# A change to a kernel

A Trainium2 kernel in Tile. Each change is traced through the code before it is run; then its result is given, and at the end why.

## The inputs

From the reference program:

~~~python
D_MODEL = 1024
BATCH = 1
SEQ = 512
DEPTH = 1
DEC_BATCH = 1
DEC_SEQ = 32
PAST_LEN = 1024
CHUNK = 64
D_HEAD = 64
H_A = 6
H_B = 6
H_M = 4
D_A = H_A * D_HEAD
D_B = H_B * D_HEAD
D_M = H_M * D_HEAD
D_MIX = D_A + D_B + D_M
A_LEFT_CHUNKS = 8
A_WINDOW = A_LEFT_CHUNKS * CHUNK
REL_CLIP = 256
H_IDX = 8
D_IDX = 32
TOPK_MAX = 256
N_MEM = 256
Q_BLOCK = 128
ROPE_THETA = 10000.0
EPS = 1e-6
ATTN_SCALE = D_HEAD ** -0.5
COL_SIZES = (D_A, D_A, D_A, D_A, D_B, D_B, D_B, D_B, D_M, D_M, H_IDX * D_IDX, D_IDX, H_IDX)
IN_COLS = sum(COL_SIZES)
kernel_name = 'hymba_chunk_band_dsa_memory_step'
_drawn_inputs = setup_inputs
def setup_inputs(seed: int = 0) -> dict:
    key = jax.random.key(seed)
    ks = jax.random.split(key, 18)
    nrm = lambda k, shape, scale=1.0: jax.random.normal(k, shape, jnp.float32) * scale
    a_rows = min(A_WINDOW, PAST_LEN)
    return {
        'x_prompt': nrm(ks[0], (BATCH, SEQ, D_MODEL)),
        'x_sample': nrm(ks[1], (DEC_BATCH, DEC_SEQ, D_MODEL)),
        'mem_prompt': nrm(ks[2], (BATCH, N_MEM, D_MODEL)),
        'cache_a_k': nrm(ks[3], (DEPTH, DEC_BATCH, a_rows, H_A, D_HEAD)),
        'cache_a_v': nrm(ks[4], (DEPTH, DEC_BATCH, a_rows, H_A, D_HEAD)),
        'cache_b_k': nrm(ks[5], (DEPTH, DEC_BATCH, PAST_LEN, H_B, D_HEAD)),
        'cache_b_v': nrm(ks[6], (DEPTH, DEC_BATCH, PAST_LEN, H_B, D_HEAD)),
        'cache_b_kidx': nrm(ks[7], (DEPTH, DEC_BATCH, PAST_LEN, D_IDX)),
        'cache_mem_k': nrm(ks[8], (DEPTH, DEC_BATCH, N_MEM, H_M, D_HEAD)),
        'cache_mem_v': nrm(ks[9], (DEPTH, DEC_BATCH, N_MEM, H_M, D_HEAD)),
        'norm_mix_g': 1.0 + nrm(ks[10], (DEPTH, D_MODEL), 0.02),
        'w_in': nrm(ks[11], (DEPTH, D_MODEL, IN_COLS), D_MODEL ** -0.5),
        'rel_bias_a': nrm(ks[12], (DEPTH, H_A, 2 * REL_CLIP + 1), 0.1),
        'norm_mem_g': 1.0 + nrm(ks[13], (DEPTH, D_MODEL), 0.02),
        'w_mem_kv': nrm(ks[14], (DEPTH, D_MODEL, 2 * D_M), D_MODEL ** -0.5),
        'w_out': nrm(ks[15], (DEPTH, D_MIX, D_MODEL), D_MIX ** -0.5),
        'norm_final_g': 1.0 + nrm(ks[16], (D_MODEL,), 0.02),
    }
def setup_inputs(seed=0):
    import zlib
    import numpy as np
    out = dict(_drawn_inputs(seed))
    spreads = {}
    factors = {'cache_a_k': 2.917,
     'norm_mix_g': 2.881,
     'rel_bias_a': 8.0,
     'norm_mem_g': 2.729,
     'norm_final_g': 2.857}
    for name, (base, spread) in spreads.items():
        noise = np.random.default_rng([zlib.crc32(name.encode()), seed]).standard_normal(out[name].shape)
        drawn = base * np.exp(spread * noise) if base else spread * noise
        out[name] = __import__('jax').numpy.asarray(drawn.astype(out[name].dtype))
    for name, factor in factors.items():
        out[name] = (out[name] * factor).astype(out[name].dtype)
    return out
~~~

## The kernel

This version passes the check below. Parts that the changes do not touch are left out, as marked.

~~~python
import heapq
from contextlib import ExitStack
import concourse.bass as bass
import concourse.tile as tile
from concourse import mybir
from concourse.masks import make_identity
from concourse._compat import with_exitstack
F32 = mybir.dt.float32
F32R = mybir.dt.float32r
BF16 = mybir.dt.bfloat16
AF = mybir.ActivationFunctionType
ALU = mybir.AluOpType
AX = mybir.AxisListType
PSUM = bass.MemoryType.PSUM
P = 128
S = 512
T = 32
N = S + T
D = 1024
NM = 256
PAST = 1024
NK = 8
NT = S // P
QA, KA, VA, GA, QB, KB, VB, GB, QM, GM, QI = 0, 384, 768, 1152, 1536, 1920, 2304, 2688, 3072, 3328, 3584
EPS = 1e-6
BIG = 1e30
TAKEN = -3e38
TOPK_P = 128
# ... lines 29 to 43 stand in the diff
        self.margin = 0.3
        self.time = 0.0
        self.window, self.busy, self.slow = 0.0, 0.0, True
        self.warm = None
    def cost(self, eng, op, outs, ins, kw):
# ... lines 49 to 53 left out
            if "tile_position" in kw:
# ... lines 55 to 143 left out
    def at(self, *tiles):
        return max(self.had(x) for x in tiles) + self.margin
    def idle(self, eng):
        return self.clk[eng.name]
    def soon(self):
        return self.now() + 0.25
    def spawn(self, gen):
        self.push(self.now(), gen)
# ... lines 152 to 171 left out
        for need in quanta:
            self.beside(max(self.had(x, "PE") for x in need))
    def wait(self, cond):
        while not cond():
            yield self.soon()
class Timed:
    def __init__(self, line, name, engine):
        self.line, self.name, self.engine = line, name, engine
    def __getattr__(self, op):
        fn = getattr(self.engine, op)
        def call(*args, **kw):
            out = kw["out"] if "out" in kw else args[0]
            outs = [out] + ([kw["accum_out"]] if "accum_out" in kw else [])
# ... lines 185 to 194 left out
class Slots:
    def __init__(self, line, pool):
        self.line, self.pool = line, pool
        self.names, self.bufs = {}, {}
    def tile(self, shape, dtype, tag=None, name=None, bufs=1):
        tag = tag or name
        free = self.free(tag)
        t = self.pool.tile(shape, dtype, tag=tag, name=name, bufs=bufs)
        self.bufs[tag] = bufs
        self.names.setdefault(tag, []).append(t.tensor.name)
        self.line.ready[t.tensor.name] = [(self.line.box(t), free, None)]
        self.line.used[t.tensor.name] = free
        return t
    def free(self, tag, k=1):
        names = self.names.get(tag, [])
        i = len(names) - self.bufs.get(tag, 1) + k - 1
        return self.line.used[names[i]] if 0 <= i < len(names) else 0.0
@with_exitstack
def hybrid_step(ctx: ExitStack, tc: tile.TileContext, a: dict):
    ctx.enter_context(tc.manual_schedule())
    nc = tc.nc
    line = Line()
    V, G, A, PE, DMA = (Timed(line, n, e) for n, e in (("DVE", nc.vector), ("POOL", nc.gpsimd), ("ACT", nc.scalar),
                                                       ("PE", nc.tensor), ("SP", nc.sync)))
    def pool(stack, name, side):
        return Slots(line, stack.enter_context(tc.tile_pool(name=name, bufs=1, side=side, reuse_waits="tile")))
    cp = pool(ctx, "cp", "left")
# ... lines 222 to 225 left out
    def bank():
        b = min(free_banks, key=lambda b: pp.free(f"b{b}"))
        free_banks.remove(b)
        t = pp.tile([P, 512], F32, tag=f"b{b}", name="bank")
        held[t.tensor.name] = b
        return t
    def give(*tiles):
        free_banks.extend(held.pop(t.tensor.name) for t in tiles)
    def room(k=1):
        yield from line.wait(lambda: len(free_banks) >= k)
        while True:
            t = sorted(pp.free(f"b{b}") for b in free_banks)[k - 1]
            if t <= line.now():
                return
            yield t
            yield from line.wait(lambda: len(free_banks) >= k)
# ... lines 242 to 244 left out
    ident = cp.tile([P, P], F32, name="ident")
    nhalf = cp.tile([P, 1], F32, name="nhalf")
    mb0 = cp.tile([P, P], F32, name="mb0")
    ka = cp.tile([P, NT, 384], F32, tag="ka", name="ka")
    va = cp.tile([P, NT, 384], F32, tag="va", name="va")
    queried, gates = [None] * 3, [None] * 3
    mk = cp.tile([P, 2, 256], F32, tag="mk", name="mk")
    mv = cp.tile([P, 2, 256], F32, tag="mv", name="mv")
    news = {}
    ysel = [None] + [cp.tile([P, P * (t + 1)], F32, name=f"ysel{t}") for t in range(1, NT)]
    ysS = cp.tile([P, PAST + T], F32, name="ysS")
# ... lines 256 to 258 left out
    normed = set()
    def either(out, in_):
        n = out.free_size()
        if line.clk["DVE"] + n / 960.0 <= line.clk["ACT"] + n / 1200.0:
            V.tensor_copy(out, in_)
        else:
            A.copy(out, in_)
    rate = {"DVE": 960.0, "ACT": 1200.0, "POOL": 480.0}
    def least(out, *engines):
        now = line.now()
        return min(engines, key=lambda e: max(line.clk[e.name], now) + out.free_size() / rate[e.name])
    def rounded(out, in_, scale=1.0):
        A.activation(out, in_, AF.Copy, scale=scale)
    def tsub(eng, out, in0, in1):
        eng.tensor_tensor(out, in0, in1, op=ALU.subtract)
    def f(t):
        return t.bitcast(F32)
    def scaled(out, in_, r):
        n = out.free_size()
        if line.clk["DVE"] + n / 960.0 <= line.clk["ACT"] + n / 1200.0:
            V.tensor_scalar(out, in_, r, None, op0=ALU.mult)
        else:
            A.activation(out, in_, AF.Copy, scale=r)
# ... lines 282 to 286 left out
    def store_new(dst, nm):
        def when():
            yield from line.wait(lambda: nm in news)
# ... lines 290 to 299 left out
    NATURAL = {"i": (QI, 296), "ka": (KA, 384), "va": (VA, 384), "kb": (KB, 384), "qb": (QB, 384), "vb": (VB, 384)}
    TURNED = {"qa": QA, "ga": GA, "qm": QM, "gm": GM, "gb": GB}
    for nm in ("i",) + EARLY + LATE:
        if nm in NATURAL:
            c0, n = NATURAL[nm]
            parties.append((nm, len(w_list), n))
            w_cols(w_in, c0, c0 + n)
        elif nm in ("mk", "mv"):
            c0 = 256 * (nm == "mv")
            w_cols(w_mem, c0, c0 + 256)
        else:
            c0 = TURNED[nm[:2]] + int(nm[2]) * P
            w_cols(w_in, c0, c0 + P, 4)
    n_in = len(w_list)
    for c0 in range(0, D, 256):
        w_cols(w_out, c0, c0 + 256, 3, 0, 3)
        w_cols(w_out, c0, c0 + 256, 2, 6, 8)
    for c0 in range(0, D, 256):
# ... lines 318 to 323 left out
    def w_load():
        party = {p + j for _, p, _ in parties for j in range(NK // 2)}
        for i, (w, k, nk, lo, hi) in enumerate(w_list):
            yield from line.wait(lambda: allowed[0] > i and len(split) > i - 4 and (i - 4 not in party or i - 4 in met))
# ... lines 328 to 331 left out
    def w_split():
        at = {}
        for i in range(len(w_list)):
            far = i >= n_in + 3 and i % 2
            yield from line.wait(lambda: len(raws) > i and (not far or wq))
            pw, n = (rp, 4) if i < 4 else (wq[0], 2) if far else (wp, 3)
            mine = at.setdefault(n, [])
            yield from line.wait(lambda: len(mine) < n or used["done"] > mine[-n])
# ... lines 340 to 353 left out
    def w_sample():
        for nm, i, n in parties:
            yield from line.wait(lambda: len(raws) > i + 1 and x_done[0] > 1)
# ... lines 357 to 359 left out
            for j in (0, 2):
                yield from line.wait(lambda: len(raws) > i + j + 1 and x_done[0] > j + 1)
# ... lines 362 to 367 left out
            if nm in ("kb", "vb"):
                yield from line.wait(lambda: 0 in over)
            out = (cp.tile([T, 384], F32, tag={"kb": "kaS", "vb": "vaS"}.get(nm, nm + "S"), name=nm + "S") if nm != "i"
                   else ix.tile([T, n], F32, name="zS"))
# ... lines 372 to 376 left out
            yield from line.wait(lambda: NT in normed)
# ... lines 378 to 395 left out
    def evict(acc, made, done, then, r0=None):
        for i in range(len(acc)):
            yield from line.wait(lambda: made[0] > i and (r0 is None or r0 + i in normed))
# ... lines 399 to 414 left out
    def group_t(done, then=None):
        H = N // 2
        acc = take(2)
        made = [0]
        line.spawn(evict(acc, made, lambda j, p: done(slice(j * H, (j + 1) * H), p[:, 0:H]), then))
        for c in range(2):
            wh, wl = w_next()
            for kk in range(4):
                k = 4 * c + kk
                yield wh, wl, xTh[c][:, kk, :], xTl[c][:, kk, :]
                for w, x, first, last in ((wh, xTh, k == 0, False), (wh, xTl, False, False), (wl, xTh, False, k == NK - 1)):
                    for j in range(2):
                        PE.matmul(acc[j][:, 0:H], w[:, kk, :], x[c][:, kk, j * H:(j + 1) * H], start=first, stop=last)
        made[0] = 2
# ... lines 429 to 433 left out
    rb = xp.tile([P, N], F32, name="rb")
# ... lines 435 to 444 left out
    def x_load():
        c = len(x_raw)
        yield from line.wait(lambda: x_done[0] > c - 3)
# ... lines 448 to 458 left out
        A.activation(h, raw, AF.Copy, scale=g)
        yield line.at(h) - 0.2
        V.scalar_tensor_tensor(l, raw, g, f(h), op0=ALU.mult, op1=ALU.subtract)
    def x_split():
        for c in range(NK // 2):
            yield from line.wait(lambda: len(x_raw) > c)
# ... lines 465 to 472 left out
    def m_split():
        for k in range(NK):
            yield from line.wait(lambda: len(m_raw) > k // 4)
# ... lines 476 to 479 left out
    def rows_load():
        i = len(rows_in)
        src = a["x_prompt"] if i < NT else a["x_sample"] if i == NT else a["mem_prompt"]
        r0 = i * P if i < NT else 0 if i == NT else (i - NT - 1) * P
        n = T if i == NT else P
        if i <= NT:
            yield from line.wait(lambda: len(normed) > i - 2)
            t = rp.tile([P, D], F32, tag="nat", name="nat", bufs=2)
        else:
            t = cp.tile([P, D], F32, tag=("rank", "gate0")[i - NT - 1], name="nat")
        DMA.dma_start(t[:n], src[r0:r0 + n, :])
        rows_in.append(t)
    def norms():
        for i in range(NT + 1 + NM // P):
            yield from line.wait(lambda: len(rows_in) > i)
# ... lines 495 to 504 left out
    def spread():
        yield from line.wait(lambda: NT in normed)
# ... lines 507 to 519 left out
    over = {}
    DMA.dma_start(gT[0], a["norm_mix_g"])
    line.until(lambda g=x_load(): next(g, 1) == 1)
# ... lines 523 to 525 left out
    idle = bank()
    def warm(until):
        fill, line.warm = line.warm, None
        while until - line.clk["PE"] > WARM:
            PE.matmul(idle[:, 0:P], ident, ident, start=True, stop=True)
        line.warm = fill
    line.warm = warm
# ... lines 533 to 535 left out
    def start():
        for what in START:
            if what == "w":
                allowed[0] += 1
                yield from line.wait(lambda: len(raws) >= allowed[0])
# ... lines 541 to 553 left out
    for nm in ("cos32", "sin32", "cos64", "sin64"):
# ... lines 555 to 557 left out
        ctab[nm + "S"] = tp.tile([T, d], F32, name=nm + "S")
    def load_tables(d):
# ... lines 560 to 562 left out
        def scale():
            for t in range(NT):
                yield from line.wait(lambda: t in normed)
# ... lines 566 to 572 left out
    def rope(out, src, rows, nh, d, cos, sin, eng=None):
# ... lines 574 to 579 left out
        V.tensor_tensor(o2, v2, sv, op=ALU.mult)
# ... lines 581 to 586 left out
    def i_done(t, acc):
# ... lines 588 to 593 left out
        yield from line.wait(lambda: t in normed)
# ... lines 595 to 613 left out
    line.warm = None
# ... lines 615 to 617 left out
    def index():
        nonlocal ip, identR
        yield from line.wait(lambda: len(indexed) == NT and NT in normed)
# ... lines 621 to 627 left out
    def stack4(dst, src, hi_slots, lo_slots):
        n = dst.shape[1]
        rows = dst.shape[0]
# ... lines 631 to 635 left out
    def stk(of, n=8):
# ... lines 637 to 644 left out
    def picks():
        for t in range(1, NT):
            yield from line.wait(lambda: scored_to[0] >= t)
# ... lines 648 to 653 left out
        yield from line.wait(lambda: "kb" in over and "qb" in over and "vb" in over)
# ... lines 655 to 699 left out
    def index_sample():
# ... lines 701 to 703 left out
        yield from line.wait(lambda: "i" in news)
# ... lines 705 to 735 left out
        for k0, n in ((0, 512), (512, 512), (1024, T)):
# ... lines 737 to 761 left out
            give(p)
        over["index_s"] = True
        line.spawn(sample_choice())
    I32 = mybir.dt.int32
# ... lines 766 to 777 stand in the diff
        V.memset(dig[0:T], 1)
        V.tensor_copy(digf, dig)
# ... lines 780 to 818 stand in the diff
        V.tensor_scalar(t, f(neg), -1.0, None, op0=ALU.mult)
        V.scalar_tensor_tensor(m, t, -1.0, t, op0=ALU.mult, op1=ALU.max)
        V.scalar_tensor_tensor(t, m, 1.1754944e-38, t, op0=ALU.is_ge, op1=ALU.mult)
        V.tensor_scalar(junkS, ysS, t, None, op0=ALU.is_gt, op1=ALU.add, accum_out=c)
        for i in range(2):
# ... lines 824 to 826 left out
            V.tensor_tensor_reduce(work, in0=work, in1=ys, scale=1.0, scalar=3e38, op0=ALU.add, op1=ALU.min,
                                   accum_out=(m, tr_)[i])
        V.tensor_tensor(m, m, tr_, op=ALU.min)
        V.tensor_scalar(c, c, float(TOPK_S), 1.0, op0=ALU.is_ge, op1=ALU.subtract)
        V.scalar_tensor_tensor(m, c, 3.4e38, m, op0=ALU.mult, op1=ALU.add)
        V.tensor_tensor(t, t, m, op=ALU.max)
        yield line.idle(V)
        V.tensor_scalar(junkS, ysS, t, None, op0=ALU.is_gt, op1=ALU.add, accum_out=c)
        V.tensor_scalar(need, c, -2.0, float(2 * TOPK_S - NKS) + 0.5, op0=ALU.mult, op1=ALU.add)
        G.iota(rank, pattern=[[-1, NKS]], base=2048, channel_multiplier=0, allow_small_or_imprecise_dtypes=True)
# ... lines 837 to 850 stand in the diff
        V.scalar_tensor_tensor(ysS, rank, cut, ysS, op0=ALU.is_le, op1=ALU.mult)
        over["choice"] = True
    line.spawn(index())
    def project(nm, dst, out_p, out_s):
        def done(t, acc):
            if nm in ("kb", "qb"):
                rope(dst[:, t, :].rearrange("p (h d) -> p h d", d=64), acc[:, 0:384], P, 6, 64,
                     ctab["cos64"][:, t, :], ctab["sin64"][:, t, :])
            else:
                scaled(dst[:, t, :], acc[:, 0:384], rs[:, t:t + 1])
        def finish():
            if out_p:
                store_rows(a[out_p], dst)
                store_new(a[out_s], nm)
            over[nm] = True
        return group_n(xTh, xTl, 384, NT, done, finish, 0, x_done)
# ... lines 867 to 881 stand in the diff
            V.scalar_tensor_tensor(qT[:, i, sl], p, -0.125, rb[:, sl], op0=ALU.mult, op1=ALU.mult)
        return group_t(done, lambda: over.update({nm: True}))
    def memory(nm, dst, out):
        def done(t, acc):
            scaled(dst[:, t, :], acc[:, 0:256], rs[:, NT + 1 + t:NT + 2 + t])
# ... lines 887 to 890 left out
    def projections(order):
        for nm in order:
            m = "abm".find(nm[1])
            if nm[0] in "qg" and nm != "qb" and gates[m] is None:
                line.until(lambda: NT + NM // P in normed and (m == 0 or m_done[0] == NK // 2))
                n = (3, 3, 2)[m]
                gates[m] = cp.tile([P, n, N], F32, tag=f"gate{m}", name="gate")
                if m != 1:
                    queried[m] = cp.tile([P, n, N], F32, tag=f"q{m}", name="queried")
# ... lines 900 to 906 left out
            else:
                of = f"new_{nm[1]}_{nm[0]}"
                line.run(project(nm, {"ka": ka, "va": va}.get(nm) or of_b[nm], None if nm == "qb" else of + "_p", of + "_s"))
    def sample(mix, nh, nb, kt, cv, qT, kn, vn, pts, zin):
# ... lines 911 to 913 left out
        if kn is not None:
            yield line.at(kn)
            yield from room()
            p = bank()
            for hp, k in enumerate(kt):
                PE.transpose(p[:, hp * T:(hp + 1) * T], kn[:, hp * P:(hp + 1) * P], ident[:T, :T])
# ... lines 920 to 926 stand in the diff
            hs = list(range(g0, min(g0 + 4, nh)))
            rows = T * len(hs)
            z = zin(g0, rows)
            yield line.at(z)
            if mix == 0:
                V.tensor_scalar(z[0:rows], z[0:rows], -1.0, None, op0=ALU.mult)
            st = cp.tile([P, 8], F32, tag="stS", name="stS", bufs=2)
            np_ = 0
            for k0 in range(0, nk, 512):
                n = min(512, nk - k0)
                yield from room()
# ... lines 938 to 949 stand in the diff
                    V.tensor_reduce(st[0:rows, 0:1], sc[0:rows, 0:n], axis=AX.X, op=ALU.min)
                    src = sc
                np_ += 1
            V.tensor_reduce(st[0:rows, 4:5], st[0:rows, 0:np_], axis=AX.X, op=ALU.min)
            yield line.at(st)
            A.activation(z[0:rows, 0:nk], src[0:rows, 0:nk], AF.Exp, scale=-1.0, bias=st[0:rows, 4:5],
                         accum_out=st[0:rows, 5:6])
# ... lines 957 to 963 left out
            for k0 in range(0, nk, 512):
# ... lines 965 to 971 left out
                pt = pts[k0 // 512]
# ... lines 973 to 982 left out
            for j0 in range(0, len(hs), 2):
                for pt, b, i, w in blocks:
                    for j in (j0, j0 + 1):
# ... lines 986 to 988 left out
                        PE.matmul(o_ps[64 * e:64 * e + 64, (h // 2) * T:(h // 2 + 1) * T], vv[0:w],
                                  pt[0:w, i * rows + T * j:i * rows + T * j + T], start=(b == 0),
                                  stop=(b * P + w == nk), tile_position=(0, 64 * e))
                yield line.soon()
# ... lines 993 to 1000 stand in the diff
        over[mix] = True
    def load_cache(tags, nb, src):
        out = []
        for i, tag in enumerate(tags):
            yield cp.free(tag)
            c = cp.tile([P, nb, src.shape[1]], F32, tag=tag, name="cache")
# ... lines 1007 to 1014 stand in the diff
        DMA.dma_start(kt[:, :, 0:S], a["cache_a_k"].rearrange("(m p) n -> p m n", p=P))
        t = cp.tile([P, 3 * S], F32, tag="qb", name="tmpA")
        z = t[:, 0:N]
        cav = yield from load_cache(("vb",), 4, a["cache_a_v"])
# ... lines 1019 to 1049 stand in the diff
    def split_k(src, w, sub):
        k = ap.tile([P, 2, S], F32R, tag="k", name="k")
        for e, r in enumerate(HEADS):
            rounded(k[r, e, 0:w], src[r])
        for e, r in enumerate(HEADS):
# ... lines 1055 to 1057 left out
    def split_q(src, scale, sub):
# ... lines 1059 to 1062 left out
        for e, r in enumerate(HEADS):
            yield line.at(q[r, e, :]) - 0.3
            if scale == 1.0:
                tsub(sub, l[r], src[r], f(q)[r, e, :])
            else:
                sub.scalar_tensor_tensor(l[r], src[r], scale, f(q)[r, e, :], op0=ALU.mult, op1=ALU.subtract)
            least(l[r], V, G).tensor_copy(q[HEADS[1 - e], e, :], f(q)[r, e, :])
# ... lines 1070 to 1075 stand in the diff
            PE.transpose(p[:, t * P:(t + 1) * P], nat[:, t, hp * P:(hp + 1) * P], ident)
        out = yield from then(p[:, 0:w], w)
        give(p)
        return out
# ... lines 1080 to 1088 stand in the diff
        c = slice(t * P, (t + 1) * P)
        for e in range(2):
# ... lines 1091 to 1103 stand in the diff
            self.q = self.needs = None
# ... lines 1105 to 1114 stand in the diff
    class Masked:
        def __init__(self, pair, t, subtrahend):
# ... lines 1117 to 1146 stand in the diff
                for e in range(2):
                    c = (2 * self.pair.hp + e) * 64
                    PE.matmul(o[64 * e:64 * e + 64, 0:P], self.pair.v()[:, b, c:c + 64],
                              pts[e][:, b * P:(b + 1) * P], start=(b == 0), stop=(b == last), tile_position=(0, 64 * e))
    class Memory(Masked):
# ... lines 1152 to 1199 stand in the diff
    def upto(n):
        return lambda: count["done"] >= n
# ... lines 1202 to 1216 stand in the diff
        units += [Masked(pair, t, lambda e, t, n, hp=hp: nbs[2 * hp + e][:, S - n:S]) for t in range(NT)]
    for hp in range(2):
        pair = Pair(2, hp, lambda hp=hp: both(split_q(queried[2][:, hp, 0:S], 1.0, G), keys_of(mk, hp)), lambda: mv)
        pair.needs = lambda hp=hp: f"qm{hp}" in over and "mk" in over and "mv" in over
        units += [Memory(pair, t, 2 + t % 3) for t in range(NT)]
    n_am = len(units)
    of_b = {}
    for hp in range(3):
        pair = Pair(1, hp, lambda hp=hp: both(turned_pair(of_b["qb"], hp, lambda p, w: split_q(p, -0.125, V)), keys_of(of_b["kb"], hp)),
                    lambda: of_b["vb"])
        pair.needs = lambda: "picks" in over
        units += [Masked(pair, t, lambda e, t, n: (mb0 if t == 0 else ysel[t])[:, 0:n]) for t in range(NT)]
    line.spawn(attention())
    projections(EARLY)
    line.until(lambda: 0 in over and 2 in over)
    of_b.update((nm, cp.tile([P, NT, 384], F32, tag=nm, name=nm)) for nm in ("kb", "qb", "vb"))
    projections(LATE)
# ... lines 1234 to 1240 stand in the diff
    oT[1] = (ob.tile([P, 3, S], F32R, name="oBh"), ob.tile([P, 3, S], F32R, name="oBl"))
    xr = [ob.tile([P, D], F32, name=f"xr{t}") for t in range(NT - 1)]
    xr += [cp.tile([P, D], F32, tag="gate2", name="xr3"), cp.tile([T, D], F32, tag="q2", name="xrS")]
    for t in range(NT):
        DMA.dma_start(xr[t], a["x_prompt"][t * P:(t + 1) * P, :])
# ... lines 1246 to 1253 stand in the diff
            kt.append(t)
        for m, t in enumerate(kt):
            DMA.dma_start(t[:, 0:PAST], a["cache_b_k"][m * P:(m + 1) * P, :])
        cbv = yield from load_cache(("gate0", "q0"), 4, a["cache_b_v"])
        yield from line.wait(lambda: "choice" in over and all(n in news for n in ("kb", "qb", "vb")))
        z2 = cp.tile([P, NKS], F32, tag="rank", name="z2")
        V.tensor_copy(z2[0:2 * T], ysS[0:2 * T])
        yield from room()
        qbS = sp.tile([P, 3, T], F32, name="qbS")
        p = bank()
        for hp in range(3):
# ... lines 1265 to 1272 stand in the diff
        ws = [w_next(1 + i) for i in range(len(parts))]
        for t in order:
            acc, = take(1)
            for i, ((m, k0, nk, p0, pn), (wh, wl)) in enumerate(zip(parts, ws)):
# ... lines 1277 to 1279 left out
                for k in range(nk):
                    st = k == 0 and (i == 0 or parts[i - 1][3] != p0)
# ... lines 1282 to 1297 left out
    for c0 in range(0, D, 256):
# ... lines 1299 to 1306 left out
    def settle(t, c0):
        rows = P if t < NT else T
        x = xr[t][:, c0:c0 + 512]
        s_ = ss[:rows, t, :]
# ... lines 1311 to 1326 left out
    for c0 in range(0, D, 512):
        line.run(out_part(((1, 3, 3, 0, 256), (1, 3, 3, 256, 256)), c0, 512, lambda t, c0=c0: line.spawn(settle(t, c0)),
                          (NT, 0, 1, 2, 3)))
# ... lines 1330 to 1341 left out
def _layout(inputs):
# ... lines 1343 to 1347 left out
    turned = {
# ... lines 1349 to 1352 left out
    arrays.update((n, np.ascontiguousarray(np.asarray(inputs[n]).reshape(s).T)) for n, s in turned.items())
# ... lines 1354 to 1385 left out
~~~

## The check

Each version is built for the chip and then run in the instruction-level simulator with its race detector on. The run must end, and the outputs must be finite and agree with the reference within bounds. A version can fail by a data race, a semaphore race, a deadlock, NaN or inf, wrong values, a read of memory that it has not written, or a refusal by the build. The simulator fills memory that was never written with NaN and refuses most reads of bytes that still belong to an earlier tile. Tile gives a tile its slot at its first write; tiles of one tag take their slots in the order in which the code first writes them, while other ready work may be reordered; a deadlock over slots is found when the kernel is built.

## Change 1, to the kernel above

~~~diff
--- before.py
+++ after.py
@@ -29,15 +29,16 @@
 TOPK_S = 256
 WV = (0, 2)
 START = "wxwxwxwtwwrrrrwwrmmrr"
+LAG = 0.2
 WARM = 0.7
-EARLY = ("ka", "va", "qa0", "ga0", "ga1", "ga2", "qa1", "qa2", "mk", "mv", "qm0", "qm1", "gm0", "gm1")
-LATE = ("vb", "kb", "qb", "gb0", "gb1", "gb2")
+EARLY = ("ka", "va", "mk", "mv", "qa0", "qa1", "qa2", "ga0", "ga1", "ga2", "qm0", "qm1", "gm0", "gm1")
+LATE = ("gb0", "kb", "gb1", "qb", "gb2", "vb")
 class Line:
     def __init__(self):
         self.clk = dict.fromkeys(("PE", "DVE", "ACT", "POOL", "SP", "DMA"), 0.0)
         self.ready, self.used = {}, {}
         self.boxes = {}
-        self.tables = {"exp": (AF.Exp,), "silu": (AF.Silu,)}
+        self.tables = {"exp": (AF.Exp, AF.Tanh)}
         self.table = None
         self.tasks = []
         self.seq = 0
@@ -766,12 +767,12 @@
     NKS = PAST + T
     HS = NKS // 2
     junkS = cp.tile([P, NKS], mybir.dt.int8, name="junkS")
-    bi = {n: cp.tile([P, 1], I32, name="bi_" + n) for n in ("thr", "flip", "neg", "ok", "dig")}
-    bf = {n: cp.tile([P, 1], F32, name="bf_" + n) for n in ("sum", "t", "c", "m", "need", "cut", "try", "dig")}
+    bi = {n: cp.tile([P, 1], I32, name="bi_" + n) for n in ("thr", "flip", "neg", "ok", "dig", "next")}
+    bf = {n: cp.tile([P, 1], F32, name="bf_" + n) for n in ("sum", "t", "c", "m", "need", "cut", "try", "dig", "min")}
     bf["ok"] = cp.tile([P, 1], BF16, name="bf_ok")
     over4 = cp.tile([P, 4, T], BF16, name="over4")
     def sample_choice():
-        thr, flp, neg, ok, dig = (bi[n] for n in ("thr", "flip", "neg", "ok", "dig"))
+        thr, flp, neg, ok, dig, nxt = (bi[n] for n in ("thr", "flip", "neg", "ok", "dig", "next"))
         s_, t, c, m, need, cut, tr_, digf, okf = (bf[n] for n in ("sum", "t", "c", "m", "need", "cut", "try", "dig", "ok"))
         G.iota(dig, pattern=[[0, 1]], base=0, channel_multiplier=1)
         V.tensor_scalar(dig, dig, 5, None, op0=ALU.logical_shift_right)
@@ -780,39 +781,39 @@
         G.memset(over4, 0.0)
         for r in range(T, P, T):
             G.tensor_copy(over4[r:r + T], ident[r:r + T, r:r + T].unsqueeze(1).broadcast_to([T, 4, T]))
-        V.memset(thr, 0)
-        V.memset(flp, 0)
-        V.memset(neg, 0)
-        def signs(of, bias):
-            yield max(line.at(bias), line.idle(A))
+        V.memset(bf["min"], float(NKS - 2 * TOPK_S) + 0.5)
+        def passed(of, bias, least_, scale=1.0):
+            yield line.at(bias)
             A.activation(junkS, of, AF.Sign, bias=bias, accum_out=s_)
-            yield max(line.at(s_), line.idle(V))
-        def passed():
-            yield line.at(okf)
+            A.activation(okf, s_, AF.Sign, bias=least_, scale=scale)
+            yield line.at(okf) - 0.2
             yield from room()
             p = bank()
             PE.matmul(p[:, 0:1], over4.rearrange("p c t -> p (c t)"), okf, start=True, stop=True)
+            yield line.at(p) - 0.1
             return p
-        enough = float(2 * TOPK_S - NKS - 1)
-        for b in (31, 30):
+        def flips(of):
+            V.tensor_scalar(flp, of, 31, None, op0=ALU.arith_shift_right)
+            V.tensor_scalar(flp, flp, -1, 0x7fffffff, op0=ALU.bitwise_xor, op1=ALU.bitwise_and)
+        V.memset(thr, 0)
+        V.tensor_scalar(neg, dig, 30, None, op0=ALU.logical_shift_left)
+        flips(neg)
+        V.tensor_tensor(neg, neg, flp, op=ALU.bitwise_xor)
+        for b in range(30, -1, -2):
+            p = yield from passed(ysS, f(neg), bf["min"])
+            V.tensor_scalar(ok, p[:, 0:1], 0.5, 1.5, op0=ALU.mult, op1=ALU.add)
+            give(p)
             if b == 30:
-                V.scalar_tensor_tensor(neg, thr, 1 << b, flp, op0=ALU.bitwise_or, op1=ALU.bitwise_xor)
-            yield from signs(ysS, f(neg))
-            V.tensor_scalar(ok, s_, enough, None, op0=ALU.is_ge)
+                V.tensor_scalar(nxt, ok, 30, None, op0=ALU.logical_shift_left)
+                flips(nxt)
+                V.scalar_tensor_tensor(nxt, dig, b - 2, flp, op0=ALU.logical_shift_left, op1=ALU.bitwise_xor)
+            if b:
+                V.scalar_tensor_tensor(neg, ok, b, nxt, op0=ALU.logical_shift_left, op1=ALU.bitwise_xor)
             V.scalar_tensor_tensor(thr, ok, b, thr, op0=ALU.logical_shift_left, op1=ALU.bitwise_or)
-            if b == 31:
-                V.tensor_scalar(flp, thr, 31, None, op0=ALU.arith_shift_right)
-                V.tensor_scalar(flp, flp, -1, 0x7fffffff, op0=ALU.bitwise_xor, op1=ALU.bitwise_and)
-        for b in range(28, -1, -2):
-            V.scalar_tensor_tensor(neg, dig, b, thr, op0=ALU.logical_shift_left, op1=ALU.bitwise_or)
-            V.scalar_tensor_tensor(neg, neg, 0, flp, op0=ALU.bitwise_or, op1=ALU.bitwise_xor)
-            yield from signs(ysS, f(neg))
-            V.tensor_scalar(okf, s_, enough, None, op0=ALU.is_ge)
-            p = yield from passed()
-            V.tensor_copy(ok, p[:, 0:1])
-            give(p)
-            V.scalar_tensor_tensor(thr, ok, b, thr, op0=ALU.logical_shift_left, op1=ALU.bitwise_or)
-        yield from line.wait(lambda: 2 in over)
+            if b > 2:
+                V.scalar_tensor_tensor(nxt, dig, b - 4, flp, op0=ALU.logical_shift_left, op1=ALU.bitwise_xor)
+                V.tensor_tensor(nxt, nxt, thr, op=ALU.bitwise_xor)
+        yield from line.wait(lambda: count["scored"] >= NT)
         rank = cp.tile([P, NKS], F32, tag="rank", name="rank")
         work = rank[:, 0:HS]
         V.scalar_tensor_tensor(neg, thr, 0, flp, op0=ALU.bitwise_or, op1=ALU.bitwise_xor)
@@ -837,14 +838,15 @@
         yield max(line.at(rank), line.idle(V))
         V.scalar_tensor_tensor(rank, ysS, t, rank, op0=ALU.is_equal, op1=ALU.mult)
         V.memset(cut, 2048.5)
+        V.scalar_tensor_tensor(tr_, digf, 1024.0, cut, op0=ALU.mult, op1=ALU.subtract)
         for b in range(10, -1, -2):
-            V.tensor_scalar(tr_, digf, float(1 << b), None, op0=ALU.mult)
-            V.tensor_tensor(tr_, tr_, cut, op=ALU.subtract)
-            yield from signs(rank, tr_)
-            V.tensor_tensor(okf, s_, need, op=ALU.is_le)
-            p = yield from passed()
-            V.scalar_tensor_tensor(cut, p[:, 0:1], -float(1 << b), cut, op0=ALU.mult, op1=ALU.add)
+            w = float(1 << b)
+            p = yield from passed(rank, tr_, need, -1.0)
+            V.tensor_scalar(m, p[:, 0:1], 0.5 * w, 1.5 * w, op0=ALU.mult, op1=ALU.add)
             give(p)
+            V.tensor_tensor(cut, cut, m, op=ALU.subtract)
+            if b:
+                V.scalar_tensor_tensor(tr_, digf, 0.25 * w, cut, op0=ALU.mult, op1=ALU.subtract)
         yield line.idle(V)
         V.tensor_scalar(ysS, ysS, t, BIG, op0=ALU.is_le, op1=ALU.mult)
         yield line.idle(V)
@@ -867,15 +869,28 @@
     gated = set()
     def gate(nm):
         m, i = "abm".index(nm[1]), int(nm[2])
-        def done(sl, p):
-            V.tensor_tensor(gates[m][:, i, sl], p, rb[:, sl], op=ALU.mult)
-        def silu():
+        def rest(g):
+            yield from line.wait(lambda: ap is not None and left["tg"] > 0)
+            left["tg"] -= 1
+            yield line.at(g) - 0.2
+            t = ap.tile([P, N // 2], F32, tag="tg", name="tg", bufs=2)
+            A.activation(t, g, AF.Tanh, scale=0.5)
+            yield line.at(t) - 0.2
+            if least(g, V, G) is V:
+                V.scalar_tensor_tensor(g, t, 1.0, g, op0=ALU.add, op1=ALU.mult)
+            else:
+                G.tensor_tensor(t, t, g, op=ALU.mult)
+                G.tensor_tensor(g, t, g, op=ALU.add)
+            left["tg"] += 1
             left[m] -= 1
             if left[m] == 0:
-                A.activation(gates[m], gates[m], AF.Silu)
                 gated.add(m)
-        return group_t(done, silu)
-    left = [3, 3, 2]
+        def done(sl, p):
+            g = gates[m][:, i, sl]
+            V.tensor_tensor(g, p, rb[:, sl], op=ALU.mult)
+            line.spawn(rest(g))
+        return group_t(done)
+    left = {0: 6, 1: 6, 2: 4, "tg": 2}
     def queries(nm):
         qT, i = queried["abm".index(nm[1])], int(nm[2])
         def done(sl, p):
@@ -920,7 +935,7 @@
             for hp, k in enumerate(kt):
                 either(k[:, nn:nk], p[:, hp * T:(hp + 1) * T])
             give(p)
-        yield line.at(*kt)
+        yield line.at(qT, *kt)
         yield from room(3)
         o_ps = bank()
         for g0 in range(0, nh, 4):
@@ -938,12 +953,12 @@
                 sc = bank()
                 for j, h in enumerate(hs):
                     r = 64 * (h % 2)
-                    PE.matmul(sc[T * j:T * j + T, 0:n], qT(h), kt[h // 2][r:r + 64, k0:k0 + n], start=True, stop=True,
+                    PE.matmul(sc[T * j:T * j + T, 0:n], qT[r:r + 64, h // 2, -T:], kt[h // 2][r:r + 64, k0:k0 + n], start=True, stop=True,
                               tile_position=(r, T * j))
                 if mix != 2:
                     V.tensor_tensor_reduce(z[0:rows, k0:k0 + n], in0=sc[0:rows, 0:n], in1=z[0:rows, k0:k0 + n],
-                                           scale=1.0, scalar=3e38, op0=ALU.add, op1=ALU.min,
-                                           accum_out=st[0:rows, np_:np_ + 1])
+                                           scale=1.0, scalar=3e38, op0=ALU.add,
+                                           op1=ALU.min, accum_out=st[0:rows, np_:np_ + 1])
                     src = z
                     give(sc)
                 else:
@@ -993,8 +1008,10 @@
         yield from line.wait(lambda: mix in gated)
         m = nh // 2
         o = cp.tile([P, 3 * T], F32, tag="oSt", name="oSt")
+        yield line.at(gates[mix], o_ps) - 0.2
         ov = o[:, 0:m * T].rearrange("p (m c) -> p m c", m=m)
-        V.tensor_tensor(ov, o_ps[:, 0:m * T].rearrange("p (m c) -> p m c", m=m), gates[mix][:, :, S:N], op=ALU.mult)
+        V.scalar_tensor_tensor(ov, o_ps[:, 0:m * T].rearrange("p (m c) -> p m c", m=m), 0.5, gates[mix][:, :, S:N],
+                               op0=ALU.mult, op1=ALU.mult)
         give(o_ps)
         rounded(oS[:, kt0:kt0 + m, 0:T], ov)
         tsub(V, oS[:, kt0:kt0 + m, T:2 * T], ov, f(oS)[:, kt0:kt0 + m, 0:T])
@@ -1007,8 +1024,6 @@
             DMA.dma_start(c, src[i * nb * P:(i + 1) * nb * P, :].rearrange("(b p) c -> p b c", p=P))
             out.append(c)
         return out
-    def half(qT):
-        return lambda h: qT[64 * (h % 2):64 * (h % 2) + 64, h // 2, -T:]
     def sample_a():
         yield from line.wait(lambda: all(n in over for n in ("qa0", "qa1", "qa2", "mk", "mv")) and "ka" in news and "va" in news)
         kt = cp.tile([P, 3, N], F32, tag="gate1", name="keysA")
@@ -1019,31 +1034,29 @@
         def zin(g0, rows):
             DMA.dma_start(z[0:rows], a["bias_s"][g0 * T:g0 * T + rows, :])
             return z
-        yield from sample(0, 6, 4, [kt[:, m, :] for m in range(3)], cav, half(queried[0]), news["ka"], news["va"],
+        yield from sample(0, 6, 4, [kt[:, m, :] for m in range(3)], cav, queried[0], news["ka"], news["va"],
                           (t[:, N:N + S], t[:, N + S:]), zin)
     def sample_m():
         yield from line.wait(lambda: all(n in over for n in ("qm0", "qm1", "mk", "mv")))
-        ckv = cp.tile([P, 4, 256], F32, tag="kb", name="cacheM")
+        t = cp.tile([P, 6 * NM], F32, tag="kb", name="cacheM")
+        ckv = t[:, 0:4 * NM].rearrange("p (b c) -> p b c", b=4)
         for i, nm in enumerate(("cache_mem_k", "cache_mem_v")):
             DMA.dma_start(ckv[:, 2 * i:2 * i + 2, :], a[nm].rearrange("(b p) c -> p b c", p=P))
-        t = cp.tile([P, NKS], F32, tag="rank", name="tmpM")
-        yield from sample(2, 4, 2, [ckv[:, m, :] for m in range(2)], [ckv[:, 2:4, :]], half(queried[2]), None, None,
-                          (t[:, NM:2 * NM],), lambda g0, rows: t[:, 2 * NM:3 * NM])
+        yield from sample(2, 4, 2, [ckv[:, m, :] for m in range(2)], [ckv[:, 2:4, :]], queried[2], None, None,
+                          (t[:, 4 * NM:5 * NM],), lambda g0, rows: t[:, 5 * NM:6 * NM])
     line.spawn(sample_a())
     line.spawn(sample_m())
     oT = [None] * 3
-    ap = bp = None
-    p2, bpx = ExitStack(), ExitStack()
+    ap = oax = None
+    p2 = ExitStack()
     def attention():
-        nonlocal ap, bp
-        yield from line.wait(lambda: all(n in over for n in ("index", "index_s", "ka", "va")))
+        nonlocal ap, oax
+        yield from line.wait(lambda: all(n in over for n in ("index", "index_s", "ka", "va")) and NT + NM // P in normed)
         ipx.close()
         ixx.close()
         oax = pool(ctx, "oax", "right")
         oT[0] = oax.tile([P, 3, S], F32R, name="oAh"), oax.tile([P, 3, S], F32R, name="oAl")
-        oT[2] = oax.tile([P, 2, S], F32R, name="oMh"), oax.tile([P, 2, S], F32R, name="oMl")
         ap = pool(p2, "ap", "right")
-        bp = pool(bpx, "bp", "right")
         line.spawn(biases())
         line.spawn(attend(0))
     HEADS = (slice(0, 64), slice(64, 128))
@@ -1070,6 +1083,7 @@
         return q, l
     def turned_pair(nat, hp, then):
         w = nat.shape[1] * P
+        yield line.at(nat[:, :, hp * P:(hp + 1) * P])
         yield from room()
         p = bank()
         for t in range(nat.shape[1]):
@@ -1080,9 +1094,12 @@
     def keys_of(nat, hp):
         return turned_pair(nat, hp, lambda p, w: split_k(p, w, V))
     def both(*gens):
-        out = []
-        for g in gens:
-            out.append((yield from g))
+        out = [None] * len(gens)
+        def go(i, g):
+            out[i] = yield from g
+        for i, g in enumerate(gens):
+            line.spawn(go(i, g))
+        yield from line.wait(lambda: all(out))
         return out
     def scores(outs, pair, t, n):
         (q, l), (k,) = pair.q, pair.k
@@ -1091,13 +1108,10 @@
             PE.matmul(outs[e], q[:, e, c], k[:, e, 0:n], start=True, stop=False)
         for e, r in enumerate(HEADS):
             PE.matmul(outs[e], l[r, c], k[r, e, 0:n], start=False, stop=True, tile_position=(64 * e, 0))
-    def small():
-        return ap.tile([P, 8], F32, tag="st", name="st", bufs=8)
     def zt(w):
         return ap.tile([P, w * P], F32, tag=f"z{w}", name="z", bufs=2)
-    def ptt(w):
-        w = 4 if w in (1, 4) else 3
-        return ap.tile([P, w * P], F32, tag=f"pt{w}", name="pt", bufs=2)
+    PLACES = {4: 3, 3: 2}
+    places = dict(PLACES)
     class Pair:
         def __init__(self, m, hp, prep, v):
             self.m, self.hp, self.prep, self.v = m, hp, prep, v
@@ -1105,10 +1119,12 @@
         def finish(self, o_ps, sl):
             n = sl.stop - sl.start
             h, l = oT[self.m]
+            yield line.at(o_ps) - LAG
             o = ap.tile([P, P], F32, tag="o", name="o", bufs=2)
-            V.tensor_tensor(o[:, 0:n], o_ps[:, 0:n], gates[self.m][:, self.hp, sl], op=ALU.mult)
+            V.scalar_tensor_tensor(o[:, 0:n], o_ps[:, 0:n], 0.5, gates[self.m][:, self.hp, sl], op0=ALU.mult,
+                                   op1=ALU.mult)
             give(o_ps)
-            yield line.at(o)
+            yield line.at(o) - LAG
             rounded(h[:, self.hp, sl], o[:, 0:n])
             yield line.at(h)
             tsub(G, l[:, self.hp, sl], o[:, 0:n], f(h)[:, self.hp, sl])
@@ -1117,30 +1133,54 @@
             self.pair, self.t, self.sub, self.n = pair, t, subtrahend, P * (t + 1)
             self.w = t + 1
             self.sl = slice(t * P, (t + 1) * P)
-        def score(self):
-            n = self.n
-            self.z, self.st = [zt(self.w), zt(self.w)], [small(), small()]
+            self.narrow = 2 * self.n <= 512
+        def begin(self):
+            self.z = [zt(self.w), zt(self.w)]
+            self.st = ap.tile([P, 8], F32, tag="st", name="st", bufs=6)
             sc = [bank(), bank()]
-            scores([s[:, 0:n] for s in sc], self.pair, self.t, n)
+            scores([x[:, 0:self.n] for x in sc], self.pair, self.t, self.n)
+            return sc
+        def exp(self, e, src):
+            st = self.st
+            A.activation(self.z[e][:, 0:self.n], src, AF.Exp, scale=-1.0, bias=st[:, e:e + 1],
+                         accum_out=st[:, 2 + e:3 + e])
+        def score(self, sc):
+            st, n = self.st, self.n
             for e in range(2):
+                yield line.at(sc[e]) - LAG
                 V.tensor_tensor_reduce(self.z[e][:, 0:n], in0=sc[e][:, 0:n], in1=self.sub(e, self.t, n), scale=1.0,
-                                       scalar=3e38, op0=ALU.add, op1=ALU.min, accum_out=self.st[e][:, 0:1])
+                                       scalar=3e38, op0=ALU.add, op1=ALU.min, accum_out=st[:, e:e + 1])
             give(*sc)
             for e in range(2):
                 z = self.z[e][:, 0:n]
-                A.activation(z, z, AF.Exp, scale=-1.0, bias=self.st[e][:, 0:1], accum_out=self.st[e][:, 1:2])
-        def norm(self, e):
-            z, st = self.z[e][:, 0:self.n], self.st[e]
-            V.reciprocal(st[:, 2:3], st[:, 1:2])
-            V.tensor_scalar(z, z, st[:, 2:3], None, op0=ALU.mult)
-        def turn(self, e):
-            p = bank()
-            for b in range(self.n // P):
-                PE.transpose(p[:, b * P:(b + 1) * P], self.z[e][:, b * P:(b + 1) * P], ident)
-            pt = ptt(self.w)
-            either(pt[:, 0:self.n], p[:, 0:self.n])
-            give(p)
-            return pt
+                yield line.at(z, st[:, e:e + 1]) - LAG
+                self.exp(e, z)
+        def norm(self):
+            st = self.st
+            yield line.at(st[:, 2:4]) - LAG
+            V.reciprocal(st[:, 4:6], st[:, 2:4])
+            for e in range(2):
+                z = self.z[e][:, 0:self.n]
+                scaled(z, z, st[:, 4 + e:5 + e])
+        def turn(self):
+            n = self.n
+            pts, p = [], None
+            for e in range(2):
+                yield line.at(self.z[e])
+                if e == 0 or not self.narrow:
+                    yield from room()
+                    p = bank()
+                c0 = e * n * self.narrow
+                for b in range(0, n, P):
+                    PE.transpose(p[:, c0 + b:c0 + b + P], self.z[e][:, b:b + P], ident)
+                if e == 1 or not self.narrow:
+                    yield line.at(p) - LAG
+                    w = 4 if self.narrow else self.w
+                    pt = ap.tile([P, w * P], F32, tag=f"pt{w}", name="pt", bufs=PLACES[w])
+                    either(pt[:, 0:c0 + n], p[:, 0:c0 + n])
+                    give(p)
+                    pts += [pt[:, 0:n], pt[:, n:2 * n]] if self.narrow else [pt[:, 0:n]]
+            return pts
         def mix(self, pts, o):
             last = self.n // P - 1
             for b in range(last + 1):
@@ -1152,48 +1192,44 @@
         def __init__(self, pair, t, w):
             self.pair, self.t, self.n, self.w = pair, t, NM, w
             self.sl = slice(t * P, (t + 1) * P)
-        def score(self):
-            self.z, self.st = [zt(self.w), zt(self.w)], [small(), small()]
-            sc = [bank(), bank()]
-            scores([s[:, 0:NM] for s in sc], self.pair, self.t, NM)
+            self.narrow = True
+        def score(self, sc):
             for e in range(2):
-                V.tensor_reduce(self.st[e][:, 0:1], sc[e][:, 0:NM], axis=AX.X, op=ALU.min)
+                yield line.at(sc[e]) - LAG
+                V.tensor_reduce(self.st[:, e:e + 1], sc[e][:, 0:NM], axis=AX.X, op=ALU.min)
             for e in range(2):
-                A.activation(self.z[e][:, 0:NM], sc[e][:, 0:NM], AF.Exp, scale=-1.0, bias=self.st[e][:, 0:1],
-                             accum_out=self.st[e][:, 1:2])
-            give(*sc)
+                yield line.at(self.st[:, e:e + 1]) - LAG
+                self.exp(e, sc[e][:, 0:NM])
+                give(sc[e])
     units = []
     count = {"scored": 0, "turned": 0, "mixed": 0, "done": 0}
     def attend(i):
         u = units[i]
         pair = u.pair
         zs = [j for j in range(i) if units[j].w == u.w]
-        pts_ = [j for j in range(i) if (units[j].w in (1, 4)) == (u.w in (1, 4))]
         yield from line.wait(lambda: not zs or count["turned"] > zs[-1])
         if pair.q is None:
             yield from line.wait(pair.needs)
             pair.q, pair.k = yield from pair.prep()
         yield line.at(*pair.q, *pair.k)
         yield from room(2)
-        u.score()
+        sc = u.begin()
+        count["scored"] += 1
         if i + 1 < len(units):
             line.spawn(attend(i + 1))
-        count["scored"] += 1
-        yield line.at(*u.z)
-        for e in range(2):
-            u.norm(e)
-        yield from line.wait(lambda: count["turned"] >= i and (not pts_ or count["mixed"] > pts_[-1]))
-        pts = []
-        for e in range(2):
-            yield line.at(u.z[e])
-            yield from room()
-            pts.append(u.turn(e))
+        yield from u.score(sc)
+        yield from u.norm()
+        w, k = (4, 1) if u.narrow else (u.w, 2)
+        yield from line.wait(lambda: count["turned"] >= i and places[w] >= k)
+        places[w] -= k
+        pts = yield from u.turn()
         count["turned"] += 1
         yield from line.wait(lambda: count["mixed"] >= i and count["done"] >= i - 1 and oT[pair.m] is not None and pair.m in gated)
         yield line.at(*pts)
         yield from room()
         o = bank()
         u.mix(pts, o)
+        places[w] += k
         count["mixed"] += 1
         yield from pair.finish(o, u.sl)
         count["done"] += 1
@@ -1202,15 +1238,19 @@
     nbs = {}
     def biases():
         for h in range(6):
-            yield from line.wait(lambda: count["scored"] >= 4 * (h // 2 - 1) + 4 if h > 1 else True)
-            yield bp.free("nb")
-            nb = bp.tile([P, S], F32, tag="nb", name="nb", bufs=2)
+            yield from line.wait(lambda: count["scored"] >= 4 * (h // 2 - 1) + 1 if h > 1 else True)
+            if h % 2 == 0:
+                t = cp.tile([P, 2, S], F32, tag="rank", name="nb") if h == 0 else oax.tile([P, 2, S], F32, tag="oM" + "hl"[h // 4], name="nb")
+            nb = t[:, h % 2, :]
             DMA.dma_start(nb, a["bias_p"][:, h, :])
-            yield line.at(nb)
-            V.tensor_scalar(nb, nb, -1.0, None, op0=ALU.mult)
-            yield line.at(nb)
-            G.memset(nb[0:64, S - 64:S], BIG)
-            nbs[h] = nb
+            if h % 2:
+                yield line.at(t)
+                V.tensor_scalar(t, t, -1.0, None, op0=ALU.mult)
+                yield line.at(t) - 0.2
+                G.memset(t[0:64, :, S - 64:S], BIG)
+                nbs.update({h - 1: t[:, 0, :], h: t[:, 1, :]})
+        yield from line.wait(lambda: count["scored"] >= 12)
+        oT[2] = oax.tile([P, 2, S], F32R, tag="oMh", name="oMh"), oax.tile([P, 2, S], F32R, tag="oMl", name="oMl")
     for hp in range(3):
         pair = Pair(0, hp, lambda hp=hp: both(split_q(queried[0][:, hp, 0:S], 1.0, G), keys_of(ka, hp)), lambda: va)
         pair.needs = lambda hp=hp: 2 * hp + 1 in nbs and f"qa{hp}" in over
@@ -1234,7 +1274,6 @@
     line.until(lambda: 1 in gated and all(n in over for n in ("kb", "qb", "vb")))
     rox.close()
     line.until(upto(n_am))
-    bpx.close()
     xpx.close()
     ob = pool(ctx, "ob", "left")
     wq.append(pool(ctx, "wq", "left"))
@@ -1246,8 +1285,8 @@
     DMA.dma_start(xr[NT], a["x_sample"])
     def sample_b():
         sp = pool(p2, "sp", "right")
-        ks = [sp.tile([P, NKS], F32, name=f"ks{i}") for i in range(2)]
-        kt = ks[:1]
+        kt = [sp.tile([P, NKS], F32, name="keysB")]
+        pts = [cp.tile([P, S], F32, tag=tag, name="ptS") for tag in ("mk", "mv")]
         for tag in ("ka", "va"):
             yield cp.free(tag)
             t = cp.tile([P, 3 * S], F32, tag=tag, name="keysB")
@@ -1265,8 +1304,8 @@
             PE.transpose(p[:, hp * T:(hp + 1) * T], news["qb"][:, hp * P:(hp + 1) * P], ident[:T, :T])
         rounded(qbS, p[:, 0:3 * T].rearrange("p (m c) -> p m c", m=3), -0.125)
         give(p)
-        yield from sample(1, 6, 8, [t[:, 0:NKS] for t in kt], cbv, half(qbS), news["kb"], news["vb"],
-                          (ks[1][:, 0:S], ks[1][:, S:2 * S], kt[2][:, NKS:]),
+        yield from sample(1, 6, 8, [t[:, 0:NKS] for t in kt], cbv, qbS, news["kb"], news["vb"],
+                          pts + [kt[2][:, NKS:]],
                           lambda g0, rows: z2 if g0 else ysS)
     line.spawn(sample_b())
     def out_part(parts, c0, n, done, order):
~~~

### Trace

1. Hunks in order.
   - Constants: `LAG`, new `EARLY`/`LATE` orders, table model `(AF.Exp, AF.Tanh)`.
   - `sample_choice`: new `nxt` and `bf["min"]`; the threshold search uses Sign outputs of ±1; the wait before `rank` becomes `count["scored"] >= NT`.
   - Cut search: same `passed` helper.
   - `gate`: Silu becomes Tanh in halves, with tag `tg` in `ap`.
   - `sample`: `qT` indexed directly, factor 0.5 on the gate.
   - `sample_m`: moved from `rank` to `kb`.
   - `attention`: pool `bp` removed, extra wait on `normed`.
   - `both` spawns its parts.
   - Units: `begin`/`score`/`norm`/`turn` split, `st` bufs=6, `pt4` bufs=3, `places` counts.
   - `biases`: tiles in `rank`, `oMh`, `oMl`.
   - `sample_b`: `pts` in tags `mk`, `mv`.

2. Gate value. `rest` forms t = tanh(g/2), then g(1+t), either by `scalar_tensor_tensor(g, t, 1.0, g, add, mult)` or by t·g followed by t·g + g. That is 2·silu(g). Do all readers halve it? `sample` has `0.5, gates[mix][:, :, S:N]` and `Pair.finish` has `0.5, gates[self.m][...]`; no other printed line reads the gates. Both take one PSUM operand and one SBUF operand, which is legal on VectorE. GpSimd touches only `t` and `g`, both in SBUF.

3. Gate counts. `group_t` makes two halves per call, so 3 gates give 6 and 2 give 4, matching `left = {0: 6, 1: 6, 2: 4, "tg": 2}`. `left["tg"] -= 1` follows its wait with no yield, so at most two `tg` tiles are open. Tanh runs in order on one engine, and each half's reader is emitted when its `t` is modelled ready; `left["tg"] += 1` comes only after that. `ap` is bound to None before any projection runs. `then=None` now reaches `evict`, whose handling is left out; `group_t` already declares that default.

4. Threshold arithmetic. `dig` is 1, 1, 2, 3 over the four row groups, and `over4` is zero on rows 0–31, so the matmul sums three signs. With c passes the sum is 2c−3, and `0.5, 1.5` gives c, from 0 to 3.
   - Start: keys 1, 2, 3 shifted by 30. Key 0x40000000 has flp 0x7fffffff, so neg is 0x3fffffff (threshold about −2). Key 0x80000000 has flp 0, so neg is −0.0. Key 0xC0000000 gives −2.0, threshold 2. The order rises correctly.
   - b=30: flp is fixed from `ok<<30`, `nxt = dig<<28 ^ flp`, `neg = ok<<30 ^ nxt`; then `nxt = dig<<26 ^ flp ^ thr`.
   - b=28: `neg = ok<<28 ^ nxt`, as wanted.
   - b=4: nxt uses shift 0. b=2: last neg, no nxt. b=0: only thr is updated.

   `flp`, `neg` and `nxt` are all written before they are read.

5. Does the changed bound matter? The old test was s ≥ 2K−NKS−1; the new one is s + NKS − 2K + 0.5 > 0, so s ≥ 2K−NKS. With G values above and E equal, s = 2G+E−NKS. A unique Kth value has G=K−1, E=1: the old rule accepts the threshold equal to it, the new one rejects it and settles just below. Then the count of `ysS > t` is at least K, so `c` becomes 0 after `is_ge, subtract`. `V.tensor_tensor(t, t, m, op=ALU.max)` then raises t to m. The printed ops agree with m being the least value above t, but the lines preparing `work` are left out. With that reading the result is the Kth value under both rules.

6. Cut search. `scale=-1.0, bias=need` gives Sign(need − s), positive where s ≤ need; the half in `need` excludes zero. `m = 0.5w·p + 1.5w` is w times the digit. `tr_` starts at 1024·dig − cut, and `0.25 * w` is the next weight, ending at 1 for b=0. It matches the removed loop.

7. Unit slots. `z{w}`: the next unit of a width waits `turned > zs[-1]`, and the transposes that last read z precede `turned += 1`. `st`: unit 4 needs unit 0 turned; unit 13 (width 3) needs unit 10; unit 20 follows unit 19, which needed unit 16. Fewer than six are open. `pt4`: unit 3 takes 2 of 3, unit 4 takes 1, and unit 5 waits until a mix returns places. `pt3` takes both of 2. Mixing needs no later unit's place, so there is no cycle.

8. Narrow layout. For n=256, e=1 starts at column 256 and the copy covers 512, exactly one bank and one `pt4` tile. `Memory` sets narrow too, with n=256. Non-narrow units give the bank back before taking the next. `sc` banks are given back inside `score`, which asks for no bank.

9. `both`. `out` holds the return values; `scores` unpacks `(q, l), (k,)`, so nonempty sequences satisfy `all(out)`. Old k readers are emitted in `begin`, before the next unit is spawned, so the replaced `k` tile has no later reader.

10. Bias tiles. h=0,1 use `rank`; h=2,3 `oMh`; h=4,5 `oMl`. The mem row `nat` held `rank` first, and `attention` now waits `NT + NM // P in normed`. At `scored >= 12` the `oM` tiles are only created; their first write is in unit 12's `finish`, behind `mixed >= 12`, after unit 11's bias reads. That closes.

11. `rank` after `scored >= NT`. `scored` now rises after `begin`, before unit 3's `score` emits its reads of `nbs[0]` and `nbs[1]`. Could `sample_choice` write the new `rank` first? If it passes its wait inside that gap, a VectorE write would wait on a VectorE read placed behind it: a deadlock. Before that wait it runs 16 rounds, each with a 1056-element Sign (about 0.9 µs at 1.2 GHz plus fixed cost), a small Sign, a matmul and several VectorE ops, about 2.5 µs or more, so roughly 40 µs. Attention waits for the same `index_s`, and also for `index`, `ka`, `va` and `normed`. Unit 3's begin needs qa0, two bias loads, one key turn and four short matmul sets; nothing in this pair forces a wait for turning. If that is done earlier, the wait is already met and unit 3's reads are long emitted. The gap is short, about the score matmuls' duration. The order is not enforced by a line, but the schedule favours the safe side.

12. Moved buffers. `cacheM` is 6·256 floats, 6144 bytes, equal to the later `kb` tile; caches take 0–1023, pt 1024–1279, z 1280–1535, disjoint. `LATE` tiles come after `2 in over`. `ptS` is 512 floats, equal to `mk`, and `sample_b` follows `upto(n_am)`. `pts + [kt[2][:, NKS:]]` is built after kt has three entries.

13. Space. `ap` gains 2176 (tg) + 2048 (pt4) − 64 (st) = 4160 bytes; `bp` loses 4096; the two new columns add a little. Later `sp` loses 4224. The total cannot be formed from the printed lines; growth is tiny.

14. Weight order. `w_sample` for kb waits `0 in over`; sample A needs only EARLY weights, which precede kb in `w_list`. No cycle shows.

15. Weighing. The arithmetic, gate scaling and slot counts agree. The riskiest access is the `rank` overwrite of step 11, which the long search before `count["scored"] >= NT` likely keeps behind unit 3's reads. The forecast is a pass, with a slot deadlock as the main alternative.

Verdict before the run: it passes the check (chance of passing: 71 in 100).

### Result

The version passed the check.

## Why change 1 passed

A near version failed with a data race:

~~~text
PsumBankConflict: PSUM bank conflict (core 0): PE WRITE(bank_1529) and the earlier PE WRITE(bank_1529) both use PSUM bank 2, partitions 0-31, and nothing orders them: the earlier instruction is PE instruction #664 and engine PE is only synchronized with PE instructions through #624. PSUM collision: two Tensor Engine matmuls from different row tiles (stationary operands at SBUF partitions 0 and 64, tiling mode 64x128) write the same PSUM bank quadrant (partitions 0-127 and 0-127) without ordering. The PE array runs different row tiles of one tiling mode concurrently; on trn2 this is NRT error 1004 (PSUM_COLLISION) at 4 or more fp32 columns per matmul and silently wrong sums at 1-2 columns.
[cut]
~~~

From that version to this one (the hunks that bear on the fault; 2 others are left out):

~~~diff
--- before.py
+++ after.py
@@ -1102,13 +1102,11 @@
         yield from line.wait(lambda: all(out))
         return out
-    def scores(outs, pair, t, n, narrow):
+    def scores(outs, pair, t, n):
         (q, l), (k,) = pair.q, pair.k
         c = slice(t * P, (t + 1) * P)
-        for es in ((0,), (1,)) if narrow else ((0, 1),):
-            for e in es:
-                PE.matmul(outs[e], q[:, e, c], k[:, e, 0:n], start=True, stop=False)
-            for e in es:
-                r = HEADS[e]
-                PE.matmul(outs[e], l[r, c], k[r, e, 0:n], start=False, stop=True, tile_position=(64 * e, 0))
+        for e in range(2):
+            PE.matmul(outs[e], q[:, e, c], k[:, e, 0:n], start=True, stop=False)
+        for e, r in enumerate(HEADS):
+            PE.matmul(outs[e], l[r, c], k[r, e, 0:n], start=False, stop=True, tile_position=(64 * e, 0))
     def zt(w):
         return ap.tile([P, w * P], F32, tag=f"z{w}", name="z", bufs=2)
@@ -1138,20 +1136,18 @@
             self.narrow = 2 * self.n <= 512
         def begin(self):
-            n = self.n
             self.z = [zt(self.w), zt(self.w)]
             self.st = ap.tile([P, 8], F32, tag="st", name="st", bufs=6)
-            sc = [bank()] if self.narrow else [bank(), bank()]
-            s = [sc[0][:, e * n:(e + 1) * n] for e in range(2)] if self.narrow else [x[:, 0:n] for x in sc]
-            scores(s, self.pair, self.t, n, self.narrow)
-            return sc, s
+            sc = [bank(), bank()]
+            scores([x[:, 0:self.n] for x in sc], self.pair, self.t, self.n)
+            return sc
         def exp(self, e, src):
             st = self.st
             A.activation(self.z[e][:, 0:self.n], src, AF.Exp, scale=-1.0, bias=st[:, e:e + 1],
                          accum_out=st[:, 2 + e:3 + e])
-        def score(self, sc, s):
+        def score(self, sc):
             st, n = self.st, self.n
             for e in range(2):
-                yield line.at(s[e]) - LAG
-                V.tensor_tensor_reduce(self.z[e][:, 0:n], in0=s[e], in1=self.sub(e, self.t, n), scale=1.0,
+                yield line.at(sc[e]) - LAG
+                V.tensor_tensor_reduce(self.z[e][:, 0:n], in0=sc[e][:, 0:n], in1=self.sub(e, self.t, n), scale=1.0,
                                        scalar=3e38, op0=ALU.add, op1=ALU.min, accum_out=st[:, e:e + 1])
             give(*sc)
~~~

The easiest break is in `scores`. Its last loop issues two 64-row matmuls, `l[r, c]` against `k[r, e, 0:n]`, at `tile_position=(64 * e, 0)`: stationary rows start at partition 0, then 64. Both outputs span 128 partitions. The Trainium skill's PSUM page says different row tiles must not access one PSUM bank at the same time, and that software must order them.

`sc = [bank(), bank()]` in `begin` keeps this right: `outs[0]` and `outs[1]` are distinct banks, for narrow units too.

The near version took `[bank()]` for narrow units and split it by columns, `sc[0][:, e * n:(e + 1) * n]`. Its message names the rule: row tiles at partitions 0 and 64, mode 64x128, both in bank 2, unordered. The pair is likely the two `l` matmuls of one narrow unit; the message names no source line. Disjoint columns did not help. Nor did the near version's per-head order, which puts the second head's full-height matmul between them: the checker counted PE synchronized only through #624. Whether that matmul would separate them on a chip is not run.

`sample` also uses two row tiles in one bank, but writes `sc[T * j:T * j + T, 0:n]`, a different 32-partition quadrant per head.

The trace in hindsight. The forecast was right. Step 15 decided it, from the arithmetic, gate and slot checks of steps 2 to 10, whose numbers recount correctly.

The trace never tested the row tiles in `scores`; of the `sc` banks step 8 said only how long they are held, so the hazard shown by the near version stayed unexamined.

The run settles step 11's deadlock doubt for this build only: the printed lines still leave that order to modelled time, and its "roughly 40 µs" is an estimate. It also settles step 13's space total, which could not be formed. Step 5 rested on omitted lines preparing `work`, and step 3 on the omitted body of `evict`.

To carry over. When a change repacks matmul outputs into fewer PSUM banks, list each matmul's row tile, tiling mode and output quadrants: different row tiles of one tiling mode need different banks or quadrants, or explicit ordering; disjoint columns did not satisfy the checker here.
